# A change to a kernel

A Trainium2 kernel in raw Bass. Each change is traced through the code before it is run; then its result is given, and at the end why.

## The inputs

From the reference program:

~~~python
D_MODEL = 1024
BATCH = 1
SEQ = 512
DEPTH = 2
HEAD_DIM = 64
BLOCK = 128
DIFF_HEADS = 6
DIFF_QK_DIM = HEAD_DIM // 2
DIFF_V_DIM = HEAD_DIM
DIFF_WIDTH = DIFF_HEADS * DIFF_V_DIM
GMLP_GROUPS = 4
GMLP_GROUP_DIM = 64
GMLP_WIDTH = GMLP_GROUPS * GMLP_GROUP_DIM
CHUNK = 128
SWA_HEADS = 6
SWA_KV_HEADS = 2
SWA_GROUP = SWA_HEADS // SWA_KV_HEADS
SWA_WIDTH = SWA_HEADS * HEAD_DIM
WINDOW = 128
MIX_WIDTH = DIFF_WIDTH + GMLP_WIDTH + SWA_WIDTH
IN_SIZES = (DIFF_HEADS * 2 * DIFF_QK_DIM, DIFF_HEADS * 2 * DIFF_QK_DIM, DIFF_WIDTH,
            GMLP_WIDTH, GMLP_WIDTH,
            SWA_WIDTH, SWA_KV_HEADS * HEAD_DIM, SWA_KV_HEADS * HEAD_DIM)
IN_WIDTH = 384 + 384 + 384 + 256 + 256 + 384 + 128 + 128
D_FF = ((-(-8 * D_MODEL // 3) + 255) // 256) * 256
PLE_DIM = 256
N_ATTN_HEADS = DIFF_HEADS + SWA_HEADS
ALIBI_MAX_EXP = 8.0
EPS = 1e-6
NEG_INF = -1e30
RET_HEADS = 4
RET_DK = 128
RET_DV = 128
RET_CHUNK = 128
RET_THETA = 10000.0
DIL_HEADS = 8
DIL_DH = 64
def setup_inputs(seed=0):
    out = dict(first_inputs(seed))
    for name, value in second_inputs(seed + 1).items():
        if name != "x":
            out[name + "_2"] = value
    return out
def setup_inputs(seed=0):
    import zlib
    import numpy as np
    out = dict(_drawn_inputs(seed))
    spreads = {}
    factors = {'lam_q2': 6.723,
     'gmlp_ln_b': 4.587,
     'swa_sinks': 5.18,
     'g_ple_gate': 3.877,
     'ffn_pre_norm_2': 4.539,
     'gla_b_a_2': 5.654,
     'ffn_post_norm_2': 4.741}
    for name, (base, spread) in spreads.items():
        noise = np.random.default_rng([zlib.crc32(name.encode()), seed]).standard_normal(out[name].shape)
        drawn = base * np.exp(spread * noise) if base else spread * noise
        out[name] = __import__('jax').numpy.asarray(drawn.astype(out[name].dtype))
    for name, factor in factors.items():
        out[name] = (out[name] * factor).astype(out[name].dtype)
    return out
~~~

## The kernel

This version passes the check below. Parts that the changes do not touch are left out, as marked.

~~~python
import math
from contextlib import ExitStack
import numpy as np
import concourse.bass as bass
from concourse import mybir
F32 = mybir.dt.float32
F32R = mybir.dt.float32r
I32 = mybir.dt.int32
ACT = mybir.ActivationFunctionType
ALU = mybir.AluOpType
AX = mybir.AxisListType
P = 128
D = 1024
S = 512
KT = D // P
TB = S // P
EPS = 1e-6
NEG = -1e30
FT = 2816 // P
LAYERS = 2
RING = 4
UNIT = 8 * P
DIFF_H, SWA_H, DIL_H, RET_H, GLA_H = 6, 6, 8, 4, 4
GLA_CHUNK = 64
GLA_DV = 256
AQ, AK, AV, BU, BV, CQ, CK, CV = 0, 3, 6, 9, 11, 13, 16, 17
RQ, RK, RV, RG, DQ, DK, DV = 0, 4, 8, 12, 16, 20, 24
GQ, GK, GA, GV, GR = 0, 4, 8, 9, 17
STAT, BCAST = 0, 1
LIN = (2, 3, 4, 5)
BACK = (2, 0, 3, 4, 5, 1, 6, 7)
def slopes():
    k = np.arange(1, 13, dtype=np.float32)
    s = np.exp2(-8.0 * k / 12)
    return s[6:], s[:6]
def linears():
    out = []
    for l in range(LAYERS):
        out += [(f"a_in{l}", 18, 18, 8), (f"a_out{l}", 8, 0, 10), (f"a_ffn_in{l}", 2 * FT, 2 * FT, 8),
                (f"a_ffn_out{l}", FT, 0, FT), (f"a_ple_up{l}", 2, 8, 0), (f"a_gate{l}", 8, 8, 8)]
    for l in range(LAYERS):
        n, cat = ((28, 8), (25, 4))[l]
        out += [(f"b_pre_in{l}", 2 * FT, 2 * FT, 8), (f"b_pre_out{l}", FT, 0, FT),
                (f"b_mix_in{l}", n, n, 8), (f"b_mix_out{l}", 8, 0, cat),
                (f"b_post_in{l}", 2 * FT, 2 * FT, 8), (f"b_post_out{l}", FT, 0, FT)]
    return out
class Linear:
    def __init__(self, n, u0, e0, m0, moving):
        self.n, self.u0, self.e0, self.m0, self.moving = n, u0, e0, m0, moving
def plan():
    u, e, m, out = 0, len(LIN), 0, {}
    for name, n, banks, moving in linears():
        out[name] = Linear(n, u, e, m, moving)
        u, e, m = u + n, e + banks, m + moving
    return out, u
# ... lines 56 to 71 left out
def program(nc, x_in, p_in, weights, cols_in, gmlp_in, dist_in, ident_in, rot_in, rotary_in,
# ... lines 73 to 75 left out
    with ExitStack() as ctx:
        def sb(name, shape, dt=F32):
            return ctx.enter_context(nc.sbuf_tensor(name, shape, dt))
        def sem(name):
            return ctx.enter_context(nc.semaphore(name))
# ... lines 81 to 96 left out
        small = sb("small", [P, 256])
# ... lines 98 to 112 left out
        banks = [ctx.enter_context(nc.psum_tensor(f"bank{i}", [P, 512], F32)) for i in range(8)]
# ... lines 114 to 125 left out
        dve_chain, act_chain = sem("dve_chain"), sem("act_chain")
# ... lines 127 to 131 left out
        vt_done, vt_copied = sem("vt_done"), sem("vt_copied")
        scores_done, scores_scaled, exp_done = sem("scores_done"), sem("scores_scaled"), sem("exp_done")
        probs_ready, pt_done, pt_copied = sem("probs_ready"), sem("pt_done"), sem("pt_copied")
        pv_done = sem("pv_done")
# ... lines 136 to 148 left out
        def ge(eng, s, v):
            if not isinstance(v, int) or v > 0:
                eng.wait_ge(s, v)
        def unit_loop(eng, n, body, tail=0):
            head = (n - tail) % RING
            for i in range(head):
                body(0, i)
            turns = (n - tail - head) // RING
            if turns:
                with eng.Fori(0, turns) as t:
                    for j in range(RING):
                        body(t, head + j)
            for i in range(n - tail, n):
                body(0, i)
        class Chain:
            def __init__(self, eng, s):
                self.eng, self.s, self.n = eng, s, 0
            def __call__(self, ins):
                ins.then_inc(self.s, 1)
                self.n += 1
                self.eng.wait_ge(self.s, self.n)
        def col(name, k=0, n=1):
            return cols[:, col_at[name] + k:col_at[name] + k + n]
# ... lines 172 to 174 left out
        def tok(tile, tb, c0, n):
            return big[:, tile, tb * P + c0:tb * P + c0 + n]
        def state(n, h):
            return y[:, 2 * (n % 2) + h // 2, (h % 2) * GLA_DV:(h % 2 + 1) * GLA_DV]
# ... lines 179 to 193 left out
                    q.v = lambda kb, h=h: tok(AV + h // 2, kb, 64 * (h % 2), 64)
                    q.first = 3e38
                    out.append(q)
            return out
        def swa_pairs(l):
            out = []
            for qb in range(TB):
                for h in range(SWA_H):
                    q = Pair()
                    kv, t = h // 3, h % 3
                    kb1 = min(TB, qb + 2)
                    q.qb, q.h, q.kb0 = qb, h, max(0, qb - 1)
                    q.nkb = kb1 - q.kb0
                    q.parts = [(big[:, CQ + t, qb * P:(qb + 1) * P], swa_keys[h][:, q.kb0 * P:kb1 * P])]
                    q.masked = h + 1
                    c0 = (q.kb0 - qb + 1) * P
                    q.bias, q.scale = swa_dist[:, c0:c0 + q.nkb * P], float(swa_slopes[h])
                    q.v = lambda kb, kv=kv: tok(CV, kb, 64 * kv, 64)
                    q.first = neg_sinks[:, h:h + 1]
                    out.append(q)
            return out
        def dil_pairs():
            out = []
            for qb in range(TB):
                for h in range(DIL_H):
                    q = Pair()
                    q.qb, q.h, q.kb0, q.nkb = qb, h, 0, qb + 1
                    q.parts = [(big[:, DQ + h // 2, qb * P:(qb + 1) * P], big[:, RQ + h, 0:(qb + 1) * P])]
                    q.masked = h + 1
                    q.bias, q.scale = logc[:, 384 - qb * P:512], 0.125
                    q.v = lambda kb, h=h: tok(DV + h // 2, kb, 64 * (h % 2), 64)
                    q.first = 3e38
                    out.append(q)
            return out
        class Attention:
            def __init__(self, pairs, heads, comps, tile0, item0, pair0, block0):
                self.pairs, self.heads, self.comps, self.tile0 = pairs, heads, comps, tile0
                self.item0, self.pair0, self.block0 = item0, pair0, block0
                self.tiles = heads // 2
            def stat(self, t, c):
                q = self.pairs[t]
                return 2 * (t % 4) + c if self.comps == 2 else 8 * (q.qb % 2) + q.h
            def steps(self):
                return len(self.pairs) + 7
            def due(self, t, lag):
                q = t - lag
                if q >= 0 and (q + 1) % self.heads == 0 and q < len(self.pairs):
                    return q // self.heads
                return None
        atts, i0, p0, b0, probs0, keys0 = [], 0, 0, 0, 0, 0
        for kind, l in (("diff", 0), ("swa", 0), ("diff", 1), ("swa", 1), ("dil", 0)):
            pairs = {"diff": diff_pairs, "swa": lambda: swa_pairs(l), "dil": dil_pairs}[kind]()
            comps = 2 if kind == "diff" else 1
            heads, tile0 = {"diff": (6, 0), "swa": (6, 5), "dil": (8, 4)}[kind]
            if kind == "dil":
                RET_BLOCK0, b0 = b0, b0 + TB
            a = Attention(pairs, heads, comps, tile0, i0, p0, b0)
            a.kind, a.layer, a.probs0, a.keys0 = kind, l, probs0, keys0
            keys0 += {"diff": 2 * DIFF_H, "swa": SWA_H, "dil": DIL_H}[kind]
            a.m0 = {"diff": lin[f"a_out{l}"].m0, "swa": lin[f"a_out{l}"].m0 + TB + 2,
                    "dil": lin["b_mix_out0"].m0 + TB}[kind]
            probs0 += len(pairs) if comps == 2 else 0
            atts.append(a)
            i0, p0, b0 = i0 + comps * len(pairs), p0 + len(pairs), b0 + TB
        DIFF_ATT, SWA_ATT, DIL_ATT = (atts[0], atts[2]), (atts[1], atts[3]), atts[4]
        GLA_BLOCK0 = b0
        VT = {"a0": ([AV, AV + 1, AV + 2, BV, BV + 1, CV], 0), "a1": ([AV, AV + 1, AV + 2, BV, BV + 1, CV], 6),
              "b0": ([RV + i for i in range(4)] + [DV + i for i in range(4)], 12),
              "b1": ([GV + i for i in range(8)], 20)}
        NORM = {}
        for l in range(LAYERS):
            for n in ("a_in", "a_out", "a_ffn_in", "a_ffn_out", "a_gate", "a_ple"):
                NORM[f"{n}{l}"] = len(NORM)
        for l in range(LAYERS):
            for n in ("b_pre_in", "b_mix_in", "b_post_in"):
                NORM[f"{n}{l}"] = len(NORM)
        NORM["final"] = len(NORM)
        XR = {}
        for n in [f"a_{k}{l}" for l in range(LAYERS) for k in ("mix", "ffn", "ple")] + [
                f"b_{k}{l}" for l in range(LAYERS) for k in ("pre", "mix", "post")]:
            XR[n] = 8 * len(XR)
        XIN = {"a_in1": "a_ple0", "b_pre_in0": "a_ple1", "b_pre_in1": "b_post0"}
        for l in range(LAYERS):
            XIN.update({f"a_ffn_in{l}": f"a_mix{l}", f"a_gate{l}": f"a_ffn{l}", f"b_mix_in{l}": f"b_pre{l}",
                        f"b_post_in{l}": f"b_mix{l}"})
        XIN = {k: XR[v] for k, v in XIN.items()}
        FFN = {n: FT * i for i, n in enumerate(("a_ffn_in0", "a_ffn_in1", "b_pre_in0", "b_post_in0", "b_pre_in1",
                                                "b_post_in1"))}
        ROTARY = {8 + i: (RQ + i, 0) for i in range(8)}
        ROTARY.update({18 + i: (DQ + i, 1) for i in range(8)})
        ROT_N = {u: i for i, u in enumerate(sorted(ROTARY))}
        RET_VT, RET_SILU = {16 + i: i for i in range(4)}, 16
        GLA_Z, GLA_ABS, GLA_EXP, GLA_LN, GLA_SUM, GLA_VT = 9, 9, 10, 11, 13, 17
        GLA_B = {13: (0, 1), 14: (2, 3)}
        GLA_SC = {15: (0, 1), 16: (2, 3)}
        A_VT, A_LAM = {9: 0, 10: 1, 11: 2, 13: 3, 14: 4}, 15
        FREE = (0, 1, 6, 7)
# ... lines 291 to 293 left out
            def load(u, slot):
                return sp.dma_start(w_raw[:, slot, :], weights[bass.ds(u, 1), :, :].rearrange("u p n -> p (u n)"))
# ... lines 296 to 313 left out
        def _(pool):
            def split(u, slot):
                pool.wait_ge(w_hi_ready, u + 1)
                nc.gpsimd.tensor_tensor(w_lo[:, slot, :], w_raw[:, slot, :], w_hi[:, slot, :].bitcast(F32),
                                        ALU.subtract).then_inc(w_lo_ready, 1)
            done = [0]
            def splits(until):
                u0 = done[0]
                turns = (until - u0) // RING
                if turns:
                    with pool.Fori(0, turns) as t:
                        for j in range(RING):
                            split(t * RING + u0 + j, (u0 + j) % RING)
                for u in range(u0 + turns * RING, until):
                    split(u, u % RING)
                done[0] = until
            def mask(dst, src, factor):
                nc.gpsimd.tensor_scalar(dst, src, factor, None, ALU.mult).then_inc(keys_masked, 1)
            for l in range(LAYERS):
# ... lines 333 to 340 left out
                pool.wait_ge(bank_free, a.e0 + CK + 1)
                pool.wait_ge(scores_done, DIFF_ATT[l].item0 + 48)
                for h in range(SWA_H):
                    mask(swa_keys[h], big[:, CK, :], col("swa_rows", h))
# ... lines 345 to 351 left out
        def _(act):
            chain = Chain(act, act_chain)
            def weight_hi(slot, loads):
                act.wait_ge(w_loaded[slot], loads)
                nc.scalar.activation(w_hi[:, slot, :], w_raw[:, slot, :], ACT.Copy).then_inc(w_hi_ready, 1)
            def after_unit(L, t, s):
                act.wait_ge(unit_done, t * RING + L.u0 + s + 1)
                loads = (L.u0 + s + RING) // RING + 1
                weight_hi((L.u0 + s) % RING, t * 16 + 16 * loads)
            def plain_units(L, beside=None):
                if beside is None:
                    unit_loop(act, L.n, lambda t, s: after_unit(L, t, s))
                    return
                unit_loop(act, 8, lambda t, s: after_unit(L, t, s))
                for s in range(8, L.n):
                    after_unit(L, 0, s)
                    beside(s)
            def square(norm, k, src):
                ge(act, sq_used, 8 * norm + k - 3)
                nc.scalar.activation(sq[:, k % 4, :], src, ACT.Square).then_inc(sq_ready, 1)
            def moving_from_x(name, gain):
                L = lin[name]
# ... lines 374 to 386 left out
            def ffn_in(name):
                L, f0 = lin[name], FFN[name]
                def body(t, s):
                    after_unit(L, t, s)
                    if s % 2 == 0:
                        act.wait_ge(bank_free, t * RING + L.e0 + s + 1)
                        ring = (s // 2) % 2
                        nc.scalar.activation(s1[:, ring, :], g1[:, ring, :], ACT.Silu).then_inc(silu_done, 1)
                unit_loop(act, L.n, body)
            def ffn_out(name, in_name, tail=0):
                L, f0 = lin[name], FFN[in_name]
                def cast(t, s):
                    act.wait_ge(hidden_ready, t * RING + f0 + s + 1)
                    src = big[:, bass.ds(t * RING + s, 1), :].rearrange("p a b -> p (a b)")
                    nc.scalar.activation(mvh[:, s % 4, :], src, ACT.Copy).then_inc(mv_hi, 1)
# ... lines 402 to 408 left out
                def body(t, s):
                    after_unit(L, t, s)
                    cast(t, s + 4)
                unit_loop(act, FT - 4, body)
                for f in range(FT - 4, FT - tail):
                    after_unit(L, 0, f)
            def emit(block_n, b, bank, tile0, tiles, scale):
                act.wait_ge(ot_done, block_n + 1)
                src = bank[:, 0:tiles * P].rearrange("p (a b) -> p a b", b=P)
                dst = mvh[:, tile0:tile0 + tiles, b * P:(b + 1) * P]
                if scale is None:
                    nc.scalar.activation(dst, src, ACT.Copy).then_inc(mv_hi, 1)
                else:
                    nc.scalar.activation(dst, src, ACT.Copy, scale=scale).then_inc(mv_hi, 1)
            def attention(a):
                n = len(a.pairs)
                for t in range(a.steps()):
                    if t < n:
                        q = a.pairs[t]
                        for c in range(a.comps):
                            slot, sc = 2 * (t % 2) + c, a.stat(t, c)
                            act.wait_ge(scores_scaled, a.item0 + a.comps * t + c + 1)
                            if a.comps == 1:
                                ge(act, pt_done, a.pair0 + t - 1)
                            else:
                                ge(act, probs_ready, a.probs0 + t - 1)
                            nc.scalar.activation(expo[:, slot, 0:q.nkb * P], scaled[:, slot, 0:q.nkb * P], ACT.Exp,
                                                 scale=-1.0, bias=neg_max[:, sc:sc + 1],
                                                 accum_out=row_sum[:, sc:sc + 1]).then_inc(exp_done, 1)
                    if 1 <= t <= n:
                        r = t - 1
                        act.wait_ge(pt_done, a.pair0 + r + 1)
                        ge(act, pv_done, a.pair0 + r - 1)
                        w = a.pairs[r].nkb * P
                        nc.scalar.activation(ptile[:, r % 2, 0:w], banks[4 + r % 2][:, 0:w],
                                             ACT.Copy).then_inc(pt_copied, 1)
                    b = a.due(t, 3)
                    if b is not None and a.kind == "diff":
                        act.wait_ge(pv_done, a.pair0 + (b + 1) * a.heads)
                        ge(act, onorm_ready, a.block0 + b)
                        nc.scalar.activation(osq[:, 0:384], banks[6 + b % 2][:, 0:384],
                                             ACT.Square).then_inc(osq_ready, 1)
                    if b is not None and a.kind == "swa":
                        act.wait_ge(sink_sum, a.layer * TB + b + 1)
                        nc.scalar.activation(sink_c[:, 0:a.heads], sink_c[:, 0:a.heads],
                                             ACT.Exp).then_inc(sink_exp, 1)
                    b = a.due(t, 6)
                    if b is not None:
                        emit(a.block0 + b, b, banks[6 + b % 2], a.tile0, a.tiles,
                             col(f"g_sub{a.layer}") if a.kind == "diff" else None)
            def transposed_value(key, i):
                tiles, n0 = VT[key]
                act.wait_ge(vt_done, n0 + i + 1)
                nc.scalar.activation(big[:, tiles[i], :], banks[6 + i % 2][:, :], ACT.Copy).then_inc(vt_copied, 1)
            def transposed_values(key, first=0):
                for i in range(first, len(VT[key][0])):
                    transposed_value(key, i)
            def silus(L, tiles):
                act.wait_ge(bank_free, L.e0 + tiles[-1] + 1)
                for m in tiles:
                    nc.scalar.activation(big[:, m, :], big[:, m, :], ACT.Silu).then_inc(mixer_gates, 1)
            def beside_a(l, s):
                if s in A_VT:
                    transposed_value(f"a{l}", A_VT[s])
                if s == A_LAM:
                    act.wait_ge(lam_sum, l + 1)
                    nc.scalar.activation(lam_s[:, 2:4], lam_s[:, 0:2], ACT.Exp).then_inc(lam_exp, 1)
            def beside_retention(s):
                if s == RET_SILU:
                    silus(lin["b_mix_in0"], range(RG, RG + RET_H))
                if s in RET_VT:
                    transposed_value("b0", RET_VT[s])
            def emit_gated(n, tile0, tiles, b):
                act.wait_ge(gated_ready, n + 1)
                src = (scr[:, 8:10, :] if tiles == 8 else gtmp[:, b % 2:b % 2 + 1, :]).rearrange(
                    "p a (b c) -> p (a b) c", c=P)
                nc.scalar.activation(mvh[:, tile0:tile0 + tiles, b * P:(b + 1) * P], src,
                                     ACT.Copy).then_inc(mv_hi, 1)
            def beside_gla(s):
                for b in range(TB):
                    if s == GLA_ABS:
                        act.wait_ge(z_done, b + 1)
                        chain(nc.scalar.activation(scr[:, 4 + b, :], banks[FREE[b]][:, :], ACT.Abs))
                    if s == GLA_EXP:
                        chain(nc.scalar.activation(scr[:, 4 + b, :], scr[:, 4 + b, :], ACT.Exp, scale=-1.0))
                    if s == GLA_LN:
                        nc.scalar.activation(scr[:, 4 + b, :], scr[:, 4 + b, :], ACT.Ln, bias=1.0).then_inc(z_soft, 1)
                for h in GLA_B.get(s, ()):
                    act.wait_ge(b_done, h + 1)
                    ge(act, b_used, h)
# ... lines 499 to 507 left out
            def gla():
                silus(lin["b_mix_in1"], range(GR + 4, GR + 8))
                for b in range(TB):
                    emit_gated(2 * LAYERS + TB + b, 0, 8, b)
            weight_hi(0, 16)
            act.wait_ge(cols_loaded, 16)
            for l in range(LAYERS):
# ... lines 515 to 517 left out
                plain_units(lin[f"a_in{l}"], lambda s: beside_a(l, s))
                transposed_values(f"a{l}", len(A_VT))
                attention(DIFF_ATT[l])
                for g in range(2):
# ... lines 522 to 524 left out
                L = lin[f"a_out{l}"]
# ... lines 526 to 538 left out
                L = lin[f"a_gate{l}"]
# ... lines 540 to 575 left out
        def _(dve):
            chain = Chain(dve, dve_chain)
            def rsqrt(out, src, scale, n):
                v, t = sm_x[:, 0:n], sm_t[:, 0:n]
                chain(nc.vector.tensor_scalar(v, src, scale, EPS, ALU.mult, ALU.add))
                chain(nc.vector.tensor_scalar(t.bitcast(I32), v.bitcast(I32), 1, None, ALU.logical_shift_right))
                chain(nc.vector.tensor_scalar(out.bitcast(I32), t.bitcast(I32), -1.0, float(0x5F3759DF),
                                              ALU.mult, ALU.add))
                for _ in range(3):
                    chain(nc.vector.scalar_tensor_tensor(out=t, in0=out, scalar=-0.5, in1=out,
                                                         op0=ALU.mult, op1=ALU.mult))
                    chain(nc.vector.tensor_tensor(t, t, v, ALU.mult))
                    chain(nc.vector.scalar_tensor_tensor(out=out, in0=t, scalar=1.5, in1=out,
                                                         op0=ALU.add, op1=ALU.mult))
            def rstd_diag(norm):
                dve.wait_ge(sq_used, 8 * (norm + 1))
                rsqrt(sm_y[:, 0:TB], banks[STAT][:, 0:TB], 1.0 / D, TB)
                nc.vector.tensor_tensor(diag[:, :, :], ident[:, :].unsqueeze(1).broadcast_to([P, TB, P]),
                                        sm_y[:, 0:TB].unsqueeze(2).broadcast_to([P, TB, P]),
                                        ALU.mult).then_inc(diag_ready, 1)
            def rstd_spread(norm):
                dve.wait_ge(bcast_done, norm + 1)
                chain(nc.vector.tensor_copy(rstd_b[:, :], banks[BCAST][:, :]))
            def rstd(norm):
                rstd_diag(norm)
                rstd_spread(norm)
            def enter(name, gain, update=None):
                L = lin[name]
                for k in range(KT + 1):
                    if update is not None and k < KT:
                        update(k)
                    if k:
                        dve.wait_ge(mv_hi, L.m0 + k)
                        nc.vector.scalar_tensor_tensor(out=mvl[:, k - 1, :], in0=x[:, k - 1, :],
                                                       scalar=col(gain, k - 1), in1=mvh[:, k - 1, :].bitcast(F32),
                                                       op0=ALU.mult, op1=ALU.subtract).then_inc(mv_lo, 1)
# ... lines 612 to 627 left out
            def add_down(L):
                def update(k):
                    if k == 0:
                        dve.wait_ge(unit_done, L.u0 + FT)
                    nc.vector.scalar_tensor_tensor(out=x[:, k, :], in0=banks[BACK[k]][:, :], scalar=0.5,
                                                   in1=x[:, k, :], op0=ALU.mult, op1=ALU.add).then_inc(x_ready, 1)
                return update
            def add_mix(L):
                def update(k):
                    dve.wait_ge(unit_done, L.u0 + k + 1)
                    nc.vector.tensor_tensor(x[:, k, :], banks[BACK[k]][:, :], x[:, k, :],
                                            ALU.add).then_inc(x_ready, 1)
                return update
            def project(name, beside=None):
                L = lin[name]
                def body(t, s):
                    dve.wait_ge(unit_done, t * RING + L.u0 + s + 1)
                    dst = big[:, bass.ds(t * RING + s, 1), :].rearrange("p a b -> p (a b)")
                    nc.vector.tensor_tensor(dst, banks[LIN[s % 4]][:, :], rstd_b[:, :], ALU.mult).then_inc(bank_free, 1)
# ... lines 647 to 655 left out
                def body(t, s):
                    ring = (s // 2) % 2
                    dve.wait_ge(unit_done, t * RING + L.u0 + s + 1)
                    dst = (g1 if s % 2 == 0 else u1)[:, ring, :]
                    nc.vector.tensor_tensor(dst, banks[LIN[s % 4]][:, :], rstd_b[:, :], ALU.mult).then_inc(bank_free, 1)
                    if s % 2:
                        dve.wait_ge(silu_done, t * 2 + f0 + s // 2 + 1)
                        dve.wait_ge(bank_free, t * RING + L.e0 + s + 1)
                        dst = big[:, bass.ds(t * 2 + s // 2, 1), :].rearrange("p a b -> p (a b)")
                        nc.vector.tensor_tensor(dst, s1[:, ring, :], u1[:, ring, :], ALU.mult).then_inc(hidden_ready, 1)
                unit_loop(dve, L.n, body)
            def ffn_out(name):
                L = lin[name]
                def body(t, s):
                    dve.wait_ge(mv_hi, t * RING + L.m0 + s + 1)
                    src = big[:, bass.ds(t * RING + s, 1), :].rearrange("p a b -> p (a b)")
                    nc.vector.tensor_tensor(mvl[:, s % 4, :], src, mvh[:, s % 4, :].bitcast(F32),
                                            ALU.subtract).then_inc(mv_lo, 1)
# ... lines 674 to 683 left out
                        body(t, 6 + j)
            def emit(m0, block_n, b, bank, tile0, tiles, scale):
                dve.wait_ge(mv_hi, m0 + 1)
                src = bank[:, 0:tiles * P].rearrange("p (a b) -> p a b", b=P)
                at = (slice(None), slice(tile0, tile0 + tiles), slice(b * P, (b + 1) * P))
                if scale is None:
                    nc.vector.tensor_tensor(mvl[at], src, mvh[at].bitcast(F32), ALU.subtract).then_inc(mv_lo, 1)
                else:
                    nc.vector.scalar_tensor_tensor(out=mvl[at], in0=src, scalar=scale, in1=mvh[at].bitcast(F32),
                                                   op0=ALU.mult, op1=ALU.subtract).then_inc(mv_lo, 1)
            def attention(a, m0):
                n, H = len(a.pairs), a.heads
                for t in range(a.steps()):
                    if a.kind == "diff" and t == 1:
                        dve.wait_ge(vt_copied, 6 * (a.layer + 1))
                    if a.kind == "diff" and 1 <= t < 14:
                        gmlp_norm(t - 1)
                    if a.kind == "diff" and t == n + 3:
                        gmlp_gate(a.layer)
                    if t < n:
                        q = a.pairs[t]
                        for c in range(a.comps):
                            i, slot, sc = a.item0 + a.comps * t + c, 2 * (t % 2) + c, a.stat(t, c)
                            w = q.nkb * P
                            dve.wait_ge(scores_done, i + 1)
                            ge(dve, exp_done, a.item0 + a.comps * (t - 1))
                            nc.vector.tensor_tensor_reduce(out=scaled[:, slot, 0:w], in0=banks[slot][:, 0:w],
                                                           in1=q.bias, scale=-q.scale, scalar=q.first,
                                                           op0=ALU.add, op1=ALU.min,
                                                           accum_out=neg_max[:, sc:sc + 1]).then_inc(scores_scaled, 1)
                    if a.comps == 2 and 1 <= t <= n:
                        r = t - 1
                        s0, sl, ring = 2 * (r % 2), a.stat(r, 0), r % 2
                        dve.wait_ge(exp_done, a.item0 + 2 * t)
                        ge(dve, pt_done, a.pair0 + r - 1)
                        chain(nc.vector.reciprocal(inv[:, 0:2], row_sum[:, sl:sl + 2]))
                        nc.vector.tensor_scalar(inv[:, 2:3], inv[:, 1:2], lam_s[:, 4:5], None, ALU.mult)
                        chain(nc.vector.tensor_scalar(comb[:, ring, :], expo[:, s0, :], inv[:, 0:1], None, ALU.mult))
                        nc.vector.scalar_tensor_tensor(out=comb[:, ring, :], in0=expo[:, s0 + 1, :],
                                                       scalar=inv[:, 2:3], in1=comb[:, ring, :],
                                                       op0=ALU.mult, op1=ALU.add).then_inc(probs_ready, 1)
                    b = a.due(t, 2)
                    if b is not None and a.kind == "swa":
                        chain(nc.vector.tensor_copy(sink_c[:, 0:8], neg_max[:, 8 * (b % 2):8 * (b % 2) + 8]))
                        nc.vector.tensor_tensor(sink_c[:, 0:H], sink_c[:, 0:H], col(f"sinks{a.layer}", 0, H),
                                                ALU.add).then_inc(sink_sum, 1)
                    b = a.due(t, 3)
                    if b is not None:
                        o = banks[6 + b % 2][:, 0:64 * H].rearrange("p (h d) -> p h d", d=64)
                        on = onorm[:, b % 2, 0:64 * H].rearrange("p (h d) -> p h d", d=64)
                        if a.kind == "diff":
                            dve.wait_ge(osq_ready, a.layer * TB + b + 1)
                            sums = sm_t[:, 8:8 + H]
                            chain(nc.vector.reduce_sum(sums, osq[:, 0:384].rearrange("p (h d) -> p h d", d=64),
                                                       AX.X))
                            rsqrt(sm_y[:, 0:H], sums, 1.0 / 64, H)
                        else:
                            dve.wait_ge(pv_done, a.pair0 + (b + 1) * H)
                            ls = row_sum[:, 8 * (b % 2):8 * (b % 2) + H]
                            dve.wait_ge(exp_done, a.item0 + (b + 1) * H)
                            if a.kind == "swa":
                                dve.wait_ge(sink_exp, a.layer * TB + b + 1)
                                chain(nc.vector.tensor_tensor(sink_c[:, 0:H], sink_c[:, 0:H], ls, ALU.add))
                                ls = sink_c[:, 0:H]
                            chain(nc.vector.reciprocal(sm_y[:, 0:H], ls))
                        ge(dve, ot_done, a.block0 + b - 1)
                        nc.vector.tensor_tensor(on, o, sm_y[:, 0:H].unsqueeze(2).broadcast_to([P, H, 64]),
                                                ALU.mult).then_inc(onorm_ready, 1)
                    b = a.due(t, 6)
                    if b is not None:
                        emit(m0 + b, a.block0 + b, b, banks[6 + b % 2], a.tile0, a.tiles,
                             col(f"g_sub{a.layer}") if a.kind == "diff" else None)
            def lam(l):
                init = 0.8 - 0.6 * math.exp(-0.3 * l)
                v = col(f"lam{l}", 0, 128).rearrange("p (a b c) -> p a b c", b=2, c=32)
                prod = onorm[:, 0, 0:64].rearrange("p (a c) -> p a c", c=32)
                chain(nc.vector.tensor_tensor(prod, v[:, :, 0, :], v[:, :, 1, :], ALU.mult))
                nc.vector.reduce_sum(lam_s[:, 0:2], prod, AX.X).then_inc(lam_sum, 1)
                dve.wait_ge(lam_exp, l + 1)
                chain(nc.vector.tensor_tensor(lam_s[:, 5:6], lam_s[:, 3:4], lam_s[:, 2:3], ALU.subtract))
                chain(nc.vector.tensor_scalar(lam_s[:, 4:5], lam_s[:, 5:6], -init, None, ALU.add))
                chain(nc.vector.tensor_scalar(neg_sinks, col(f"sinks{l}", 0, SWA_H), -1.0, None, ALU.mult))
                chain(nc.vector.tensor_scalar(col(f"g_sub{l}"), col(f"g_sub{l}"), 1.0 - init, None, ALU.mult))
            def gmlp_norm(i):
                if i < 4:
                    for m in range(2):
                        last = nc.vector.bn_stats(stats6[:, 6 * m:6 * m + 6], tok(BV + m, i, 0, P))
                    chain(last)
                    chain(nc.vector.bn_aggr(mean_var[:, 2 * i:2 * i + 2], stats6[:, 0:12]))
                elif i == 4:
                    rsqrt(sm_y[:, 8:8 + TB], mean_var[:, 1:8:2], 1.0, TB)
                elif i < 9:
                    b = i - 5
                    vn = big[:, BV:BV + 2, b * P:(b + 1) * P]
                    chain(nc.vector.tensor_scalar(vn, vn, mean_var[:, 2 * b:2 * b + 1], sm_y[:, 8 + b:9 + b],
                                                  ALU.subtract, ALU.mult))
                else:
                    m = (i - 9) % 2
                    row, op = (tab[:, 0:256], ALU.mult) if i < 11 else (tab[:, 256:512], ALU.add)
                    vn = big[:, BV + m, :].rearrange("p (b c) -> p b c", c=P)
                    last = nc.vector.tensor_tensor(vn, vn, row[:, m * P:(m + 1) * P].unsqueeze(1).broadcast_to(
                        [P, TB, P]), op)
                    if i == 12:
                        last.then_inc(vn_ready, 1)
                    else:
                        chain(last)
            def gmlp_gate(l):
                for g in range(2):
                    dve.wait_ge(mixed_done, 2 * l + g + 1)
                    t = gtmp[:, g, :].rearrange("p (b c) -> p b c", c=P)
                    chain(nc.vector.tensor_tensor(t, banks[1 + 2 * g][:, :].rearrange("p (b c) -> p b c", c=P),
                                                  tab[:, 1024 + g * P:1024 + (g + 1) * P].unsqueeze(1).broadcast_to(
                                                      [P, TB, P]), ALU.add))
                    nc.vector.tensor_tensor(gtmp[:, g, :], gtmp[:, g, :], big[:, BU + g, :],
                                            ALU.mult).then_inc(gated_ready, 1)
            def gmlp_low(m0):
                for g in range(2):
                    dve.wait_ge(mv_hi, m0 + g + 1)
                    nc.vector.tensor_tensor(mvl[:, 3 + g, :], gtmp[:, g, :], mvh[:, 3 + g, :].bitcast(F32),
                                            ALU.subtract).then_inc(mv_lo, 1)
            def centre(n, src):
                for h in range(n):
                    last = nc.vector.bn_stats(norm_stats[:, 6 * h:6 * h + 6], src(h))
                chain(last)
                for h in range(n):
                    last = nc.vector.bn_aggr(mean_var[:, 2 * h:2 * h + 2], norm_stats[:, 6 * h:6 * h + 6])
                chain(last)
                rsqrt(sm_y[:, 0:n], mean_var[:, 1:2 * n:2], 1.0, n)
            def normalise(heads, src, dst, h0=0):
                for h in range(heads):
                    last = nc.vector.tensor_scalar(dst(h), src(h), mean_var[:, 2 * (h0 + h):2 * (h0 + h) + 1],
                                                   sm_y[:, h0 + h:h0 + h + 1], ALU.subtract, ALU.mult)
                last.then_inc(onorm_ready, 1)
            def rotary(i, m, kind):
                dve.wait_ge(rot_done, i + 1)
                nc.vector.tensor_tensor(scr[:, i % 2, :], banks[i % 2][:, :], y[:, 2 * kind + 1, :], ALU.mult)
                chain(nc.vector.tensor_tensor(big[:, m, :], big[:, m, :], y[:, 2 * kind, :], ALU.mult))
                nc.vector.tensor_tensor(big[:, m, :], big[:, m, :], scr[:, i % 2, :], ALU.add).then_inc(rotated, 1)
            def beside_retention(s):
                if s == 8:
                    dve.wait_ge(tables, 16 * 6)
                if s in ROTARY:
                    rotary(ROT_N[s], *ROTARY[s])
# ... lines 827 to 847 left out
            def gated(b, m0, src, gate, dst, block0, g0):
                n = 4 * len(src)
                dve.wait_ge(mixer_gates, RET_H if n == 4 else RET_H + n)
                dve.wait_ge(ot_done, block0 + b + 1)
                for i, bank in enumerate(src):
                    if i + 1 == len(src) and i:
                        chain(last)
                    last = nc.vector.tensor_tensor(dst[:, i, :].rearrange("p (a c) -> p a c", c=P),
# ... lines 856 to 920 left out
            nc.vector.memset(ones[:, :], 1.0).then_inc(ones_set, 1)
            nc.vector.memset(small[:, :], 0.0).then_inc(bank_free, len(LIN))
            update = None
            n_tables = 0
            for l in range(LAYERS):
# ... lines 926 to 947 left out
                def update(k):
                    add(k)
                    if k == 1:
                        dve.wait_ge(unit_done, up.u0 + 2)
                        for n in range(4):
                            nc.vector.tensor_copy(big[:, 4 + n, :], banks[LIN[n]][:, :]).then_inc(bank_free, 1)
                enter(f"a_gate{l}", f"a_gate{l}", update)
                rstd(NORM[f"a_gate{l}"])
                L = lin[f"a_gate{l}"]
# ... lines 957 to 967 left out
            for l in range(LAYERS):
# ... lines 969 to 982 left out
                L = lin[f"b_mix_out{l}"]
# ... lines 984 to 995 left out
        def _(pe):
            def three(bank, slot, tile, k, first, last):
                hi, lo = w_hi[:, slot, tile * P:(tile + 1) * P], w_lo[:, slot, tile * P:(tile + 1) * P]
                nc.tensor.matmul(bank[:, :], hi, mvh[:, k, :], start=first, stop=False)
                nc.tensor.matmul(bank[:, :], hi, mvl[:, k, :], start=False, stop=False)
                return nc.tensor.matmul(bank[:, :], lo, mvh[:, k, :], start=False, stop=last)
            def wide(name):
                L = lin[name]
                back = [f"a_out{l}" for l in range(LAYERS)] + [f"b_mix_out{l}" for l in range(LAYERS)]
                def body(t, s):
                    slot = (L.u0 + s) % RING
                    pe.wait_ge(w_lo_ready, t * RING + L.u0 + s + 1)
                    bank = banks[BACK[s] if name in back else LIN[s % 4]]
                    if name not in back:
                        pe.wait_ge(bank_free, t * RING + L.e0 + s - 3)
                    for k in range(8):
                        last = three(bank, slot, k, k, k == 0, k == 7)
                    last.then_inc(unit_done, 1)
                return L, body
            def sum_squares(norm, k):
                pe.wait_ge(sq_ready, 8 * norm + k + 1)
                for b in range(TB):
                    last = nc.tensor.matmul(banks[STAT][:, b:b + 1], sq[:, k % 4, b * P:(b + 1) * P],
                                            ones[:, 0:1], start=(k == 0 and b == 0), stop=(k == 7),
                                            skip_group_check=True)
                last.then_inc(sq_used, 1)
            def stats(norm):
                pe.wait_ge(sq_ready, 8 * norm + 2)
                for k in range(KT):
                    sum_squares(norm, k)
            def spread(norm):
                pe.wait_ge(diag_ready, norm + 1)
                nc.tensor.matmul(banks[BCAST][:, :], ones[:, :], diag[:, :, :].rearrange("p a b -> p (a b)"),
                                 start=True, stop=True).then_inc(bcast_done, 1)
            def from_x(name, norm, beside=None):
                L, body = wide(name)
                def product(j, k):
                    last = three(banks[LIN[j]], (L.u0 + j) % RING, k, k, k == 0, k == KT - 1)
                    if k == KT - 1:
                        last.then_inc(unit_done, 1)
# ... lines 1036 to 1060 left out
            def rest(L, body, done):
                head = (L.n - done) % RING
                for i in range(done, done + head):
                    body(0, i)
                turns = (L.n - done - head) // RING
                if turns:
                    with pe.Fori(0, turns) as t:
                        for j in range(RING):
                            body(t, done + head + j)
            def from_cat(name):
                L, body = wide(name)
                pe.wait_ge(mv_lo, L.m0 + L.moving)
                return L, body
            def down(name):
                L = lin[name]
                def body(t, s, first=False):
                    slot = (L.u0 + s) % RING
                    pe.wait_ge(w_lo_ready, t * RING + L.u0 + s + 1)
                    pe.wait_ge(mv_lo, t * RING + L.m0 + s + 1)
                    for n in range(8):
                        if first and BACK[n] in LIN:
                            pe.wait_ge(bank_free, L.e0 - 3 + LIN.index(BACK[n]))
                        last = three(banks[BACK[n]], slot, n, s % 4, first, s == FT - 1)
                    last.then_inc(unit_done, 1)
# ... lines 1085 to 1091 left out
            def ple_unit(l, n0):
                L = lin[f"a_ple_up{l}"]
                i = n0 // 4
                pe.wait_ge(w_lo_ready, L.u0 + i + 1)
                pe.wait_ge(p_lo, l + 1)
                for n in range(4):
                    pe.wait_ge(bank_free, L.e0 + n0 + n - 3)
                    for k in range(2):
                        last = three(banks[LIN[n]], (L.u0 + i) % RING, 2 * n + k, 4 + k, k == 0, k == 1)
                last.then_inc(unit_done, 1)
            def transpose_value(key, i):
                tiles, n0 = VT[key]
                ge(pe, vt_copied, n0 + i - 1)
                for b in range(TB):
                    last = nc.tensor.transpose(banks[6 + i % 2][:, b * P:(b + 1) * P],
                                               big[:, tiles[i], b * P:(b + 1) * P], ident[:, :])
                last.then_inc(vt_done, 1)
            def transpose_values(key, first=0):
                for i in range(first, len(VT[key][0])):
                    transpose_value(key, i)
            def attention(a):
                n, H = len(a.pairs), a.heads
                def scores(t):
                    q = a.pairs[t]
                    ge(pe, scores_scaled, a.item0 + a.comps * (t - 1))
                    if q.qb == 0:
                        pe.wait_ge(keys_masked, a.keys0 + q.masked)
                    for c, (lhs, rhs) in enumerate(q.parts):
                        nc.tensor.matmul(banks[2 * (t % 2) + c][:, 0:q.nkb * P], lhs, rhs, start=True,
                                         stop=True).then_inc(scores_done, 1)
                scores(0)
                for t in range(a.steps()):
                    if t + 1 < n:
                        scores(t + 1)
                    if 1 <= t <= n:
                        r = t - 1
                        q = a.pairs[r]
                        if a.comps == 2:
                            pe.wait_ge(probs_ready, a.probs0 + r + 1)
                            src = comb[:, r % 2, :]
                        else:
                            pe.wait_ge(exp_done, a.item0 + r + 1)
                            src = expo[:, 2 * (r % 2), :]
                        ge(pe, pt_copied, a.pair0 + r - 1)
                        for kb in range(q.nkb):
                            last = nc.tensor.transpose(banks[4 + r % 2][:, kb * P:(kb + 1) * P],
                                                       src[:, kb * P:(kb + 1) * P], ident[:, :])
                        last.then_inc(pt_done, 1)
                    if 2 <= t <= n + 1:
                        r = t - 2
                        q = a.pairs[r]
                        pe.wait_ge(pt_copied, a.pair0 + r + 1)
                        if r == 0 and a.kind == "diff":
                            pe.wait_ge(vt_copied, 6 * (a.layer + 1))
                        if q.h == 0 and q.qb >= 2:
                            pe.wait_ge(mv_lo, a.m0 + q.qb - 1)
                        elif q.h == 0 and a.kind == "swa":
                            pe.wait_ge(mv_lo, a.m0 - 2 - TB + q.qb + 3)
                        for kb in range(q.nkb):
                            last = nc.tensor.matmul(banks[6 + q.qb % 2][:, q.h * 64:(q.h + 1) * 64],
                                                    ptile[:, r % 2, kb * P:(kb + 1) * P], q.v(q.kb0 + kb),
                                                    start=(kb == 0), stop=(kb == q.nkb - 1))
                        last.then_inc(pv_done, 1)
                    if a.kind == "diff" and t == n + 1:
                        gmlp(a.layer)
                    b = a.due(t, 5)
                    if b is not None:
                        transpose_out(a.block0 + b, [banks[6 + b % 2]], a.tiles, onorm[:, b % 2:b % 2 + 1, :])
            def transpose_out(block_n, dst, tiles, src):
                pe.wait_ge(onorm_ready, block_n + 1)
                for m in range(tiles):
                    last = nc.tensor.transpose(dst[m // 4][:, (m % 4) * P:(m % 4 + 1) * P],
                                               src[:, m // 4, (m % 4) * P:(m % 4 + 1) * P], ident[:, :])
                last.then_inc(ot_done, 1)
            def gmlp(l):
                pe.wait_ge(tables, 16 * (2 * l + 2))
                pe.wait_ge(vn_ready, l + 1)
                for g in range(4):
                    p0 = 64 * (g % 2)
                    for b in range(TB):
                        last = nc.tensor.matmul(banks[1 + 2 * (g // 2)][p0:p0 + 64, b * P:(b + 1) * P],
                                                tok(BV + g // 2, b, p0, 64), tab[:, 512 + g * P:512 + (g + 1) * P],
                                                start=True, stop=True)
                    if g % 2:
                        last.then_inc(mixed_done, 1)
            def beside_a(l, s):
                if s == min(A_VT):
                    pe.wait_ge(consts, 32)
                if s in A_VT:
                    i = A_VT[s]
                    pe.wait_ge(bank_free, lin[f"a_in{l}"].e0 + VT[f"a{l}"][0][i] + 1)
                    transpose_value(f"a{l}", i)
            def beside_retention(s):
                L = lin["b_mix_in0"]
                if s in ROTARY:
                    (m, kind), i = ROTARY[s], ROT_N[s]
                    pe.wait_ge(bank_free, L.e0 + m + 1)
                    ge(pe, rotated, i - 1)
                    nc.tensor.matmul(banks[i % 2][:, :], rot[:, kind, :], big[:, m, :], start=True,
                                     stop=True).then_inc(rot_done, 1)
                if s in RET_VT:
                    pe.wait_ge(bank_free, L.e0 + RV + RET_VT[s] + 1)
                    transpose_value("b0", RET_VT[s])
            def retention():
                pe.wait_ge(rotated, 16)
                for h in range(RET_H + 1):
                    if h < RET_H:
                        for jt in range(TB):
                            i = TB * h + jt
# ... lines 1201 to 1216 left out
            def beside_gla(s):
                L = lin["b_mix_in1"]
# ... lines 1219 to 1287 left out
            for l in range(LAYERS):
                from_x(f"a_in{l}", NORM[f"a_in{l}"], lambda s: beside_a(l, s))
                pe.wait_ge(bank_free, lin[f"a_in{l}"].e0 + 18)
                transpose_values(f"a{l}", len(A_VT))
                attention(DIFF_ATT[l])
                attention(SWA_ATT[l])
# ... lines 1294 to 1327 left out
def tiles_of(w):
    k, n = w.shape
    return w.reshape(k // P, P, n // P, P).transpose(2, 1, 0, 3).reshape(n // P, P, k)
def weight_units(i):
    out = []
    def ffn(gate, up, down):
        g, u = tiles_of(gate), tiles_of(up)
        out.append(np.stack([g, u], axis=1).reshape(-1, P, UNIT))
        out.append(down.reshape(FT, P, D))
# ... lines 1337 to 1360 left out
def column_table(i):
    at, n = column_layout()
    t = np.zeros((P, n), np.float32)
    for l in range(LAYERS):
# ... lines 1365 to 1368 left out
        t[:, at[f"g_sub{l}"]] = np.tile(i["g_diff_sub"][l], 2)
# ... lines 1370 to 1383 left out
def gmlp_table(i):
    out = []
    for l in range(LAYERS):
        w = i["w_spatial"][l].transpose(2, 0, 1).reshape(P, 4 * P)
        bias = np.repeat(i["b_spatial"][l].reshape(2, 2, 1, P), 64, axis=2).reshape(2, P, P)
        out.append(np.concatenate([np.tile(i["gmlp_ln_g"][l], (P, 1)), np.tile(i["gmlp_ln_b"][l], (P, 1)), w,
                                   bias.transpose(1, 0, 2).reshape(P, 2 * P)], axis=1))
    return np.ascontiguousarray(np.stack(out))
# ... lines 1392 to 1423 left out
def kernel(**inputs):
# ... lines 1425 to 1438 left out
    args = [nc.dram_tensor(f"in_{k}", a.shape, mybir.dt.from_np(a.dtype), kind="ExternalInput").ap()
            for k, a in arrays.items()]
    out = nc.dram_tensor("out_y", (P, KT, S), F32, kind="ExternalOutput").ap()
# ... lines 1442 to 1446 left out
~~~

## The check

Each version is built for the chip and then run in the instruction-level simulator with its race detector on. The run must end, and the outputs must be finite and agree with the reference within bounds. A version can fail by a data race, a semaphore race, a deadlock, NaN or inf, wrong values, a read of memory that it has not written, or a refusal by the build. The simulator fills memory that was never written with NaN and refuses most reads of bytes that still belong to an earlier tile.

## Change 1, to the kernel above

~~~diff
--- before.py
+++ after.py
@@ -234,7 +234,7 @@
                 q = self.pairs[t]
                 return 2 * (t % 4) + c if self.comps == 2 else 8 * (q.qb % 2) + q.h
             def steps(self):
-                return len(self.pairs) + 7
+                return len(self.pairs) + 8
             def due(self, t, lag):
                 q = t - lag
                 if q >= 0 and (q + 1) % self.heads == 0 and q < len(self.pairs):
@@ -452,7 +452,7 @@
                         act.wait_ge(sink_sum, a.layer * TB + b + 1)
                         nc.scalar.activation(sink_c[:, 0:a.heads], sink_c[:, 0:a.heads],
                                              ACT.Exp).then_inc(sink_exp, 1)
-                    b = a.due(t, 6)
+                    b = a.due(t, 7)
                     if b is not None:
                         emit(a.block0 + b, b, banks[6 + b % 2], a.tile0, a.tiles,
                              col(f"g_sub{a.layer}") if a.kind == "diff" else None)
@@ -727,7 +727,7 @@
                         chain(nc.vector.tensor_copy(sink_c[:, 0:8], neg_max[:, 8 * (b % 2):8 * (b % 2) + 8]))
                         nc.vector.tensor_tensor(sink_c[:, 0:H], sink_c[:, 0:H], col(f"sinks{a.layer}", 0, H),
                                                 ALU.add).then_inc(sink_sum, 1)
-                    b = a.due(t, 3)
+                    b = a.due(t, 4)
                     if b is not None:
                         o = banks[6 + b % 2][:, 0:64 * H].rearrange("p (h d) -> p h d", d=64)
                         on = onorm[:, b % 2, 0:64 * H].rearrange("p (h d) -> p h d", d=64)
@@ -749,7 +749,7 @@
                         ge(dve, ot_done, a.block0 + b - 1)
                         nc.vector.tensor_tensor(on, o, sm_y[:, 0:H].unsqueeze(2).broadcast_to([P, H, 64]),
                                                 ALU.mult).then_inc(onorm_ready, 1)
-                    b = a.due(t, 6)
+                    b = a.due(t, 8)
                     if b is not None:
                         emit(m0 + b, a.block0 + b, b, banks[6 + b % 2], a.tile0, a.tiles,
                              col(f"g_sub{a.layer}") if a.kind == "diff" else None)
@@ -1154,7 +1154,7 @@
                         last.then_inc(pv_done, 1)
                     if a.kind == "diff" and t == n + 1:
                         gmlp(a.layer)
-                    b = a.due(t, 5)
+                    b = a.due(t, 6)
                     if b is not None:
                         transpose_out(a.block0 + b, [banks[6 + b % 2]], a.tiles, onorm[:, b % 2:b % 2 + 1, :])
             def transpose_out(block_n, dst, tiles, src):
~~~

### Trace

1. Hunks in order.
   - `steps()` goes from `len(self.pairs) + 7` to `+ 8`, on all three engines and for all five attentions.
   - The ACT emit moves from lag 6 to 7: it waits on `ot_done`, reads `banks[6 + b % 2]`, writes `mvh`, increments `mv_hi`.
   - The DVE normalisation moves from lag 3 to 4: it touches `osq`, `row_sum`, `sink_c`, `sm_t`, `sm_y`, bank 6/7, `onorm`, `onorm_ready`.
   - The DVE emit moves from lag 6 to 8: bank 6/7 and `mvh` are read, `mvl` written, `mv_lo` incremented.
   - PE `transpose_out` moves from lag 5 to 6: it reads `onorm`, writes bank 6/7, increments `ot_done`.
   - No shape, operand or allocation changes.

2. Does every block still get its last stage? With n = 24 (H = 6) the last pair is 23, and DVE emit falls at t = 23 + 8 = 31. `range(32)` ends at 31. For dil, n = 32, emit is at 39 and `range(40)` ends at 39. ACT ends at n+6 and PE at n+5. All four blocks are emitted, so the `mv_hi` and `mv_lo` totals stay whole.

3. Can the PE's `mv_lo` wait close a cycle? PV with `q.h == 0`, `qb >= 2` waits `a.m0 + q.qb - 1`, so emit of block qb-2 must be done.
   - H = 6, qb = 2: PE waits at t = 14. Block 0 ends at pair 5: onorm at DVE 9, transpose at PE 11, ACT emit at 12, DVE emit at 13.
   - DVE step 13 needs scores 13, issued by `scores(t + 1)` in PE step 12. Its probabilities need exp of pair 12 and `pt_done` count 11, both available earlier.
   - ACT step 12 needs `pt_done` for pair 11, made by PE step 12. The PE reaches 14 without needing the emit. In diff, its `probs_ready` wait at step 14 already needs DVE step 14, which follows the emit in DVE order.
   - qb = 3 is the same shifted by 6: PE 20, DVE 19.
   - Dil, qb = 2: PE waits at 18, DVE emits at 15.
   The wait can be met each time.

4. Do the remaining waits agree, for block end q? ACT squares at q+3 after PV from PE q+2; DVE q+4 waits `osq_ready`; PE q+6 waits `onorm_ready`; ACT q+7 waits `ot_done`; DVE q+8 waits `mv_hi`. PE q+6 needs DVE probabilities from q+6 and ACT copies from q+5. ACT q+7 needs DVE q+7 and PE q+7. Each edge points to an equal or earlier step, and same-step edges follow code order. The drain steps have the trailing chain.

5. Is bank 6/7 overwritten while still read? Diff: ACT squares, DVE waits `osq_ready`, multiplies, PE waits `onorm_ready` and transposes, ACT waits `ot_done`, DVE waits `mv_hi`. Swa and dil DVE wait on `pv_done`. PV of block b+2 waits for the emit's `mv_lo`. Block b+1 uses the other bank. That also separates engines by bank, as the Trainium skill's PSUM page requires.

6. Diff to swa: swa PV for qb 0 and 1 waits `a.m0 - 2 - TB + q.qb + 3`, which is L.m0+3 and L.m0+4. These cover diff blocks 2 and 3, the last users of banks 6 and 7. DVE issues those emits inside the diff call.

7. Are small buffers reused too soon?
   - `row_sum` in swa: block 0 is read at DVE step 9; the same columns are rewritten by exp of pair 12, which waits `scores_scaled` from DVE step 12. The read is chained. Dil: read at 11, rewrite at 16.
   - `sink_c`: block 0 used at step 9, refilled for block 1 at step 13.
   - `osq`: block 1's square waits `onorm_ready` at `block0 + 1`, after block 0's sums.
   - `onorm`: block b waits `ot_done` at `block0 + b - 1`, so block b-2 was transposed.

8. New coincidences on DVE. At t = 9 `gmlp_norm(8)` reads `sm_y[:, 11:12]` and is chained; normalisation then writes `sm_y[:, 0:6]`, disjoint. `sums` is `sm_t[:, 8:14]`, while `rsqrt` scratch is columns 0 to 5. At t = n+3 `gmlp_gate` now precedes the last normalisation. Its `mixed_done` comes from PE step n+1, before PE's last `onorm_ready` wait at n+5. It uses banks 1 and 3, not 6 or 7.

9. The omitted parts (calls around attention, `retention`, `gated`) are not visible. Each engine still finishes an attention call with the same totals, and queue order across calls is unchanged.

10. Forecast: the schedule is only stretched, and no fault was found. The riskiest access is PV of block b+2 into the bank whose DVE emit is now two steps later; `pe.wait_ge(mv_lo, a.m0 + q.qb - 1)` closes it, with one DVE step to spare for H = 6. The version should pass.

Verdict before the run: it passes the check (chance of passing: 94 in 100).

### Result

The version failed with a data race.

~~~text
RaceCondition: Single-core race (core 0)
READ(small) without proper synchronization with prior op WRITE(small) which is DVE instruction #400, but this READ is only synchronized with DVE instructions through #398.
Prior Instruction I-4277 : DVE TENSOR_TENSOR_REDUCE_ADD_MIN wait:S[exp_done]>=69 out=[dt.float32@y_set:[[4096, 128], [1, 256]], dt.float32@small_set+60:[[256, 128], [1, 1]]] in=[dt.float32@bank0_set:[[512, 128], [1, 256]], dt.float32@tab_set+2176:[[2560, 128], [1, 256]], dt.float32@small_set+148:[[256, 128], [1, 1]], -0.09921257197856903] isa_opcode=174 verify=True op_name=TENSOR_TENSOR_REDUCE_ADD_MIN rd1_en=True subdim=0 shape=CustomDveShape.TTSS imm2=0.0 row=1 perf_max=0 stateful=False 
Current Instruction I-4281 : DVE TensorCopy out=[dt.float32@small_set+160:[[256, 128], [1, 8]]] in=[dt.float32@small_set+56:[[256, 128], [1, 8]]]  update:S[dve_chain]++1
~~~

## Trying a fix

`I-4277` has `wait:S[exp_done]>=69`. With `item0` 48 for the first swa call that is step 22: pair 22, block 3, head 4, writing `small` column 60 of `neg_max`. `I-4281` is the `sink_c` copy of columns 56 to 63 at step 25. Steps from 24 on issue no reduce, so the last `exp_done` wait, 70 at step 23, covers only pair 21. Before the change block 2's DVE emit ran at step 23; its `mv_hi` wait followed ACT's exp of pair 23 and so ordered both reduces. `a.due(t, 8)` moves it to step 25, behind the copy. A repair must order pairs 22 and 23 before the copy. A `scores_scaled` wait for the block's pairs does so directly and keeps every new lag; it serves both swa layers. Diff and dil have no such copy.

~~~diff
--- before.py
+++ after.py
@@ -725,4 +725,5 @@
                     b = a.due(t, 2)
                     if b is not None and a.kind == "swa":
+                        dve.wait_ge(scores_scaled, a.item0 + (b + 1) * H)
                         chain(nc.vector.tensor_copy(sink_c[:, 0:8], neg_max[:, 8 * (b % 2):8 * (b % 2) + 8]))
                         nc.vector.tensor_tensor(sink_c[:, 0:H], sink_c[:, 0:H], col(f"sinks{a.layer}", 0, H),
~~~

The count `a.item0 + (b + 1) * H` is reached by the block's last reduce, so the copy follows every write to its six live columns. The increments come from DVE reduces already issued, so the wait cannot deadlock; later increments follow the counted ones, as for ACT's waits on the same semaphore. What remains is another order that the old emit lag supplied by accident, perhaps in left-out lines; none shows in the printed ones. Chance of passing: 88 in 100.

The patched version passed the check.

The run confirms that the added `scores_scaled` wait removes the race; the patched version was not run on a chip. It cures the fault: for block 3 it orders both reduces before the copy. For blocks 0 to 2 the score waits already do so, so only block 3 gains an order, and every lag of the change stays. An `exp_done` wait of the same count is another possible mend. "the last `exp_done` wait" is last only before the copy: step 27 waits again.

## Why change 1 failed

The message shows the checker's rule for DVE: queue order alone does not synchronise a read with an earlier DVE write. The Trainium skill's VectorE page says DRAIN does not make a same-engine read-after-write safe. The emit wait that protected the copy before the change takes its count from the `m0` given to the DVE's `attention`, in a left-out line; that the kernel before the change passes the check agrees with the count read here. Pair 23 writes a column directly before it, so a chip could read that stale (not run); pair 22 has one DVE op between, which removed staleness in that page's measurements.

The trace in hindsight. Step 7 went wrong. It treated `sink_c` only as a destination, "block 0 used at step 9, refilled for block 1 at step 13", and never followed the copy's source `neg_max`. Its writer, the `tensor_tensor_reduce`, increments `scores_scaled` but is not chained. No step asked which DVE wait covers that write.

Running the copy by hand shows it. Blocks 0, 1 and 2 are read at t = 7, 13 and 19. The score wait in the same step covers pairs through 5, 11 and 17, exactly enough. Block 3 has no score wait in its own step, because `if t < n:` has stopped them. Its cover had to come from the emit that step 1 lists as moved from lag 6 to 8.

Step 4 checked that waits can be met, not what ordering a moved wait had supplied to its neighbours. Step 10's "no fault was found" therefore does not hold. Its PV access is closed by the `mv_lo` wait as stated.

To carry over. When a change delays a stage containing a wait on an in-order engine, list the reads and writes between the wait's old and new places that need an earlier access, on the same engine or another, to be complete. For each, recount which wait still covers that earlier access, especially in the last block, where per-iteration waits have stopped.
